# A change to a kernel

A Trainium2 kernel in raw Bass. Each change is traced through the code before it is run; then its result is given, and at the end why.

## The inputs

From the reference program:

~~~python
D_MODEL = 1024
BATCH = 1
SEQ = 256
DEPTH = 2
CTX_LEN = 256
GRID_W = 64
N_EVEN = (DEPTH + 1) // 2
N_ODD = DEPTH // 2
EPS = 1e-6
MLA_HEADS = 8
QK_NOPE = 64
QK_ROPE = 32
QK_HEAD = QK_NOPE + QK_ROPE
V_HEAD = 64
Q_LORA = 256
KV_LORA = 128
MLA_WIDTH = MLA_HEADS * V_HEAD
ROPE_BASE = 10000.0
ATTN_BLOCK = 128
S5_WIDTH = 512
S5_GROUP = 16
S5_GROUPS = S5_WIDTH // S5_GROUP
S5_STATE = 64
S5_MIN_STEP = 1e-3
S5_MAX_STEP = 1e-1
EVEN_IN = Q_LORA + KV_LORA + QK_ROPE + S5_WIDTH
EVEN_OUT = MLA_WIDTH + S5_WIDTH
HY_WIDTH = D_MODEL
FILT_EMB = 33
FILT_BANDS = (FILT_EMB - 1) // 2
FILT_HIDDEN = 64
SHORT_CONV = 3
HY_MIN_DECAY = -math.log(1e-2) / 1.5
HY_MAX_DECAY = -math.log(1e-2) / 0.3
N_EXPERTS = 64
TOP_K = 6
EXPERT_FF = 256
SHARED_FF = 256
ROUTE_SCALE = 2.5
MOE_BLOCK = 256
kernel_name = 'hybrid_mla_s5_hyena_moe_prefix_dit'
~~~

The reference program's inputs, by name, type and shape:

~~~text
x: float32 [1, 256, 1024]
c: float32 [1, 1024]
ctx: float32 [1, 256, 1024]
c_ctx: float32 [1024]
ada_w: float32 [2, 1024, 6144]
ada_b: float32 [2, 6144]
ev_w_in: float32 [1, 1024, 928]
mla_q_norm: float32 [1, 256]
mla_w_uq: float32 [1, 256, 768]
mla_kv_norm: float32 [1, 128]
mla_w_ukv: float32 [1, 128, 1024]
mla_q_qknorm: float32 [1, 96]
mla_k_qknorm: float32 [1, 96]
s5_lam_re: float32 [1, 2, 32, 64]
s5_lam_im: float32 [1, 2, 32, 64]
s5_log_step: float32 [1, 2, 32]
s5_b_re: float32 [1, 2, 32, 64, 16]
s5_b_im: float32 [1, 2, 32, 64, 16]
s5_c_re: float32 [1, 2, 32, 16, 64]
s5_c_im: float32 [1, 2, 32, 16, 64]
s5_d: float32 [1, 512]
s5_glu_w: float32 [1, 512, 512]
s5_glu_b: float32 [1, 512]
ev_w_out: float32 [1, 1024, 1024]
hy_w_in: float32 [1, 1024, 3072]
hy_conv_w: float32 [1, 3, 3072]
hy_conv_b: float32 [1, 3072]
hy_f_w1: float32 [1, 33, 64]
hy_f_b1: float32 [1, 64]
hy_f_w2: float32 [1, 64, 64]
hy_f_b2: float32 [1, 64]
hy_f_w3: float32 [1, 64, 2048]
hy_f_freq: float32 [1, 64]
hy_bias: float32 [1, 1024]
hy_w_out: float32 [1, 1024, 1024]
moe_router_w: float32 [2, 1024, 64]
moe_router_b: float32 [2, 64]
moe_w_gate: float32 [2, 64, 1024, 256]
moe_w_up: float32 [2, 64, 1024, 256]
moe_w_down: float32 [2, 64, 256, 1024]
moe_sh_gate: float32 [2, 1024, 256]
moe_sh_up: float32 [2, 1024, 256]
moe_sh_down: float32 [2, 256, 1024]
~~~

## The kernel

This version passes the check below. Parts that the changes do not touch are left out, as marked.

~~~python
import math
from contextlib import ExitStack
import numpy as np
import concourse.bass as bass
from concourse import mybir
F32 = mybir.dt.float32
U32 = mybir.dt.uint32
BF16 = mybir.dt.bfloat16
ALU = mybir.AluOpType
ACT = mybir.ActivationFunctionType
AX = mybir.AxisListType
P = 128
D = 1024
KD = D // P
L = 256
EPS = 1e-6
HEADS, NOPE, ROPE, VH = 8, 64, 32, 64
QKH = NOPE + ROPE
QL, KVL = 256, 128
G5, C5, N5 = 32, 16, 64
T5 = 8
NCH = 2 * L // T5
XCH = L // T5
NT5 = G5
GP = G5 // 2
TW = T5 * C5
# ... lines 27 to 31 left out
FH, FE = 64, 33
RING, FIRST_SLOT, SHARED = 6, 2, 1
# ... lines 34 to 41 stand in the diff
OV_SEL, OV_INDEX, OV_TURNED, OV_HIDDEN, OV_HIDDEN_TURNED, OV_ROWS, OVD = 2, 8, 10, 11, 12, 13, 13
OVP = 6
RPT = TOPK
WEXP = KD * FF * 2 + (FF // P) * D
ADC = 512
NADC = 2 * 6 * D // ADC
# ... lines 48 to 53 left out
    out, at = {}, 0
# ... lines 55 to 58 left out
COLS, NCOLS = offsets((("ada_b", 2 * 48 * 2), ("c", KD * 2), ("qn", 2), ("kvn", 1), ("qqk", 1), ("kqk", 1),
# ... lines 60 to 63 left out
CST, NCST = offsets((("ident", P), ("cos", L), ("sin", L), ("swap", QKH), ("eye16", C5), ("pick", 2 * HEADS - 1), ("fold", 2 * 10)))
MCST, NMCST = offsets((("tri", P), ("iota", S), ("iota_more", L - S), ("tok", 2), ("row", 2), ("beyond", 1)))
HCST, NHCST = offsets((("fc", 2 * L), ("fs", 2 * L), ("ic", 2 * L), ("is", 2 * L), ("decay", 2 * HYW), ("zemb", L)))
class Chain:
    def __init__(self, eng, semaphore, sem):
        self.eng, self.own, self.sem, self.n, self.counts = eng, semaphore, sem, 0, {}
    def __call__(self, ins):
        self.n += 1
        ins.then_inc(self.own, 1)
        self.eng.wait_ge(self.own, self.n)
    def then(self, ins, name):
        self.counts[name] = self.counts.get(name, 0) + 1
        ins.then_inc(self.sem(name), 1)
        self.eng.wait_ge(self.sem(name), self.counts[name])
def program(nc, A):
    with ExitStack() as ctx:
        sems = {}
        def sem(name):
            if name not in sems:
                sems[name] = ctx.enter_context(nc.semaphore(name))
            return sems[name]
        NAR = 53120
        ar = ctx.enter_context(nc.sbuf_tensor("arena", [P, NAR], F32))
        ps = ctx.enter_context(nc.psum_tensor("ps", [P, 8, 512], F32))
# ... lines 88 to 96 left out
        def at(a, width, rows=P):
            return ar[0:rows, a:a + width]
        r_cst, r_cols, r_x, r_h = region(NCST), region(NCOLS), region(KD * L), region(2 * KD * L)
        r_mod, r_ones, r_row, r_sc = region(192), region(P), region(1024), region(16)
        r_eps, r_st, r_flag, r_pad = region(1), region(34), region(2), region(3)
        r_free = top[0]
        ident = at(r_cst, P)
        ones = at(r_ones, P)
        def cst(name, rows=P):
# ... lines 106 to 109 left out
        def tiles(a, k, n, rows=P):
# ... lines 111 to 113 left out
        hX = tiles(r_h, KD, L)
        sqX = tiles(r_h + KD * L, KD, L)
        mod = at(r_mod, 192).rearrange("p (l j k m) -> p l j k m", l=2, j=6, k=KD)
# ... lines 117 to 123 stand in the diff
        ra, rb, rc, rd = region(8192), region(9216), region(4096), region(4096)
        re, rh, rf, rg = region(2048), region(NS5P), region(4096), region(2560)
        ri, rj, rk, rl = region(89 * NT5), region(512), region(2048), region(35 * 64)
        rz = region(KD * (4 * GROUP - 2))
# ... lines 128 to 134 stand in the diff
        qh = tiles(ra + 4096, HEADS, L, QKH)
        vt = tiles(ra + 6144, 4, 512)
        w_out = tiles(ra, KD, D)
        bm = at(rb, 4096).rearrange("p (b t r m) -> p b t r m", b=2, t=8, r=2)
# ... lines 139 to 142 left out
        ctr = at(rb + 4096, NT5 * 144).rearrange("p (g d j c) -> p g d j c", d=2, j=9, c=C5)
        ctn = at(rb + 4096 + NT5 * 144, NT5 * 144).rearrange("p (g d j c) -> p g d j c", d=2, j=9, c=C5)
        bt = at(rd, 4096).rearrange("p (b r t m) -> p b r t m", b=2, r=2, t=8)
        turn_tmp = tiles(rk, HEADS, L, QKH)
        kk = at(rg, 4 * 240).rearrange("p (i j c) -> p i j c", j=15, c=C5)
        toep = tiles(rd, G5, TW)
        bdr = at(re, NT5 * 32).rearrange("p (t m) -> p t m", m=32)
        bdi = at(re + NT5 * 32, NT5 * 32).rearrange("p (t m) -> p t m", m=32)
        U = tiles(rf, G5, NCH)
# ... lines 152 to 155 left out
        w_ukv = at(rg + 1536, 1024)
        ctab_tmp = at(rf, 8 * 144).rearrange("p (g j c) -> p g j c", g=8, j=9)
        att = tiles(r_row, 4, L)
        cx = tiles(rk, KD, L)
        kvl, krl, ql = at(rk, 512), at(rk + 512, 512, QKH), tiles(rk + 1024, 2, L)
# ... lines 161 to 171 stand in the diff
        def s5(name):
            a, w = S5P[name]
# ... lines 174 to 214 left out
        NR = 4
# ... lines 216 to 261 left out
        def scol(li, j, k, m=0):
            return mod[:, li, j, k, m:m + 1]
        score_bank = (0, 1, 5)
        def ada_chunk(pe, i):
            c = (i - FIRST) % GROUP
            if i == FIRST + GROUP:
                pe.wait_ge(sem("modc_ready"), 1)
            for half in range(2):
                pe.wait_ge(sem(f"ada_in{half}"), 16 * (i - FIRST + 1))
                for k in range(4):
                    a = 2 * (GROUP - 1 - c)
                    last = pe.matmul(ps[32 * k:32 * k + 2 * GROUP, 7, :], scz[:, 4 * half + k, a:a + 2 * GROUP], ada_half(i, half)[:, k],
                                     start=c == 0 and half == 0, stop=c == GROUP - 1 and half == 1, skip_group_check=True)
                last.then_inc(sem("ada_used" if half == 0 else "ada_mm"), 1)
        def ada_turn(pe, n):
            pe.wait_ge(sem("adrow_ready"), 2 + n)
            for j in range(4):
                last = pe.matmul(ps[:, 7, 2 * GROUP * j:2 * GROUP * (j + 1)], adline[:, j * P:(j + 1) * P], cst("fold"), start=True, stop=True)
            last.then_inc(sem("ada_turned"), 1)
# ... lines 281 to 283 left out
        def ada_copy(act, f, ch, n):
            act.wait_ge(sem("ada_turned"), 2 + n)
            c0 = 4 * (FIRST + GROUP * n)
            ch.then(f(modc[:, c0:c0 + 4 * GROUP].rearrange("p (c j) m -> p j c m", j=4),
                      ps[:, 7, 0:8 * GROUP].rearrange("p (j c m) -> p j c m", j=4, m=2), ACT.Copy), "modc_ready")
        def turned(act, f, ch, n):
# ... lines 290 to 301 stand in the diff
            def load(dst, src, name, n=16):
                sp.dma_start(dst, src).then_inc(sem(name), 16)
            def ada_load(i):
# ... lines 305 to 312 stand in the diff
                        sp.wait_ge(sem("ada_used" if half == 0 else "ada_mm"), i - FIRST if half == 0 else i)
                    load(ada_half(i, half), A["ada_w"][i][:, 4 * half:4 * half + 4], f"ada_in{half}")
# ... lines 315 to 327 left out
            sp.wait_ge(sem("u_evicted"), 4)
            load(scr["u_scr"].rearrange("(i p) t c -> p i (t c)", p=P), u_sb.rearrange("p i t c -> p i (t c)"), "uscr_out")
            sp.wait_ge(sem("uscr_out"), 16)
# ... lines 331 to 342 stand in the diff
            for t in range(T5):
# ... lines 344 to 356 stand in the diff
                load(rw, A["router_w"][li], "rw_in")
                load(at(rtb, NE), A["router_b"][li:li + 1].broadcast_to([P, NE]), "rw_in")
# ... lines 359 to 365 stand in the diff
                load(wring[:, slot_of(5)], A["w_experts"][li, 5], f"w_slot{slot_of(5)}")
                for e in range(RING, NE):
                    sp.wait_ge(sem("dn_mm"), li * NP + (e - RING) // 2 + 1)
                    load(wring[:, slot_of(e)], A["w_experts"][li, e], f"w_slot{slot_of(e)}")
                sp.wait_ge(sem("dn_mm"), (li + 1) * NP)
                def more(s, i):
# ... lines 372 to 380 stand in the diff
                if i >= 3:
                    sp.wait_ge(sem("hy_proj"), i - 2)
# ... lines 383 to 388 left out
            sp.wait_ge(sem("hy_proj"), 6)
            load(hyo, A["hy_w_out"], "hyo_in")
            moe_loads(1)
            for q in range(2):
                sp.wait_ge(sem("moe_x"), KD + 4 * (q + 1))
                load(A["out"][:, 4 * q:4 * q + 4], xT[:, 4 * q:4 * q + 4], "out_done")
            sp.wait_ge(sem("out_done"), 32)
        @block.gpsimd
        def _(pool):
# ... lines 398 to 403 stand in the diff
            pool.wait_ge(sem("kvl_evicted"), 2)
            pool.wait_ge(sem("proj_mm"), 7)
            ch.then(pool.tensor_copy(kh[NOPE:QKH], krl[NOPE:QKH].unsqueeze(1).broadcast_to([ROPE, HEADS, 2 * L])), "kr_copied")
# ... lines 407 to 417 left out
            pool.wait_ge(sem("est_ready"), 8)
# ... lines 419 to 421 left out
            a, b, src, n = pair_a, pair_b, tree, 16
            for out in (est[:, 0:8], tree[:, 0:4], est[:, 0:2], st[:, 2:3]):
# ... lines 424 to 430 left out
                src = out
# ... lines 432 to 435 left out
            pool.wait_ge(sem("combined"), 1)
            ch.then(pool.tensor_copy(stb, st[:, 1 + XCH:1:-1].rearrange("p s r (g d) -> p s r g d", d=2)[:, :, :, :, 1]), "scan_done")
            def moe_pool(li):
# ... lines 439 to 441 left out
                def stand(name, count):
                    pool.wait_ge(sem(name), count)
# ... lines 444 to 462 left out
        def _(pe):
            def mm(out, lhsT, rhs, start, stop, skip=False):
                return pe.matmul(out, lhsT, rhs, start=start, stop=stop, skip_group_check=skip)
# ... lines 466 to 469 left out
            def token_norms(first, bank, use):
# ... lines 471 to 475 left out
                pe.wait_ge(sem("rr_ready"), use + 1)
                for t in range(2):
# ... lines 478 to 487 stand in the diff
                        off = (2 * i + d) * TW
                        for b, tab in ((bdr, ctr), (bdi, ctn)):
                            for q in range(4):
                                g = 8 * half + 4 * i + q
                                last = mm(ps[32 * q:32 * q + 32, bank, off:off + TW], b[:, 2 * g + d],
                                          tab[:, g, d, j0:j0 + T5].rearrange("p j c -> p (j c)"), b is bdr, b is bdi)
# ... lines 494 to 510 stand in the diff
            for i in range(FIRST):
                pe.wait_ge(sem(f"ada_c{i}"), 16)
# ... lines 513 to 522 left out
            for bank, c0, m in ((0, QL, P), (1, QL + KVL - NOPE, QKH)):
# ... lines 524 to 528 left out
                last.then_inc(sem("proj_mm"), 1)
# ... lines 530 to 533 left out
            last.then_inc(sem("proj_mm"), 1)
            ada_chunk(pe, FIRST + 2)
            def proj_u(i):
                for k in range(KD):
                    last = mm(ps[:, 3 + i, :], w_in[:, k, UOFF + i * P:UOFF + (i + 1) * P], hT[:, k], k == 0, k == KD - 1)
                last.then_inc(sem("proj_mm"), 1)
# ... lines 540 to 559 left out
            for h in range(HEADS):
                for k in range(2):
                    last = mm(ps[0:QKH, 3 + h // 2, (h % 2) * L:(h % 2 + 1) * L], w_uq[:, k, h * QKH:(h + 1) * QKH], ql[:, k], k == 0, k == 1)
                if h % 2:
                    last.then_inc(sem("head_mm"), 1)
            pe.wait_ge(sem("kvl_normed"), 1)
            pe.wait_ge(sem("bm_evicted"), 8)
            for h in range(HEADS):
# ... lines 568 to 655 stand in the diff
                h, t = n // 2, n % 2
# ... lines 657 to 691 stand in the diff
                if n + 2 < 2 * HEADS:
                    scores(n + 2)
                pe.wait_ge(sem("prob_ready"), n + 1)
                if n >= 2:
                    pe.wait_ge(sem("pT_ready"), n - 1)
# ... lines 697 to 721 stand in the diff
                    mm(ps[:, j // 2, (j % 2) * L:(j % 2 + 1) * L], w_out[:, k, j * P:(j + 1) * P], att[:, k], j % 2 == 0 and k == 0, False, skip=True)
            pe.wait_ge(sem("z_ready"), 2)
# ... lines 724 to 733 left out
            def moe_pe(li):
                def turn(out, in_, one, first):
                    return mm(out, in_, one, True, True) if first else pe.transpose(out, in_, one)
                def gate_up_half(n, k0):
                    for k in range(k0, k0 + 4):
                        for g in range(2):
                            rows = slice(g * S, (g + 1) * S)
# ... lines 741 to 769 left out
                def find_tokens(q):
                    pe.wait_ge(sem("sel_ready"), li * (NE // SG) + q + 1)
                    for e in range(SG * q, SG * q + SG):
                        rows = slice((e % 2) * S, (e % 2 + 1) * S)
# ... lines 774 to 801 left out
                for n in range(NP):
# ... lines 803 to 830 left out
                    for c in range(2):
                        for f in range(2):
                            for g in range(2):
                                rows = slice(g * S, (g + 1) * S)
# ... lines 835 to 942 left out
        def _(act):
            ch = Chain(act, sem("act_chain"), sem)
            def f(out, in_, func, **kw):
                return act.activation(out, in_, func, **kw)
# ... lines 947 to 949 left out
            def rms(bank, n, count, name, rows=P, width=D, out=None):
                act.wait_ge(sem(name), count)
# ... lines 952 to 967 left out
            for k in range(KD):
                f(hT[:, k, L:2 * L], hT[:, k, L:2 * L], ACT.Identity, scale=scol(0, 1, k), bias=scol(0, 0, k)).then_inc(sem("h_x"), 1)
            act.wait_ge(sem("proj_mm"), 1)
            ch.then(f(kvl, ps[:, 0, :], ACT.Copy), "kvl_evicted")
            act.wait_ge(sem("proj_mm"), 2)
            ch.then(f(krl, ps[0:QKH, 1, :], ACT.Copy), "kvl_evicted")
            act.wait_ge(sem("proj_mm"), 3)
# ... lines 975 to 977 left out
            def u_evict(i):
                act.wait_ge(sem("proj_mm"), 4 + i)
                ch.then(f(u_sb[:, i], ps[:, 3 + i, :].rearrange("p (c t) -> p t c", t=T5), ACT.Copy), "u_evicted")
# ... lines 981 to 989 stand in the diff
            ch.then(rms(1, 512, 3, "norm_mm", width=KVL), "rms_ready")
# ... lines 991 to 994 left out
            for n in range(4, 8):
                b_evict(n)
            def square_head(n):
                if n >= 3:
                    act.wait_ge(sem("rot_mm"), n - 2)
                src = qh[:, 2 * n:2 * n + 2].rearrange("p h t -> p (h t)") if n < 4 else kh[:, n - 4]
                ch.then(f(sqh[:, n % 3], src, ACT.Square), "sq_head")
            for b in range(4):
                act.wait_ge(sem("head_mm"), b + 1)
                ch.then(f(qh[:, 2 * b:2 * b + 2].rearrange("p h t -> p (h t)"), ps[0:QKH, 3 + b, :], ACT.Copy), "qh_evicted")
                if b < 3:
                    square_head(b)
            for h in range(HEADS):
# ... lines 1008 to 1050 stand in the diff
                    act.wait_ge(sem("pT_mm"), n - 2)
# ... lines 1052 to 1064 stand in the diff
                ch.then(f(yT.rearrange("p i t c -> p i (t c)")[:, j], ps[:, 5 + j // 2, (j % 2) * L:(j % 2 + 1) * L], ACT.Sigmoid, bias=col("glub", j)), "glu_sig")
            def square_as_added(name, count):
                f(at(r_pad + 2, 1), at(r_eps, 1), ACT.Sqrt)
                for k in range(KD):
                    act.wait_ge(sem(name), count + k + 1)
                    f(sqX[:, k], xT[:, k], ACT.Square).then_inc(sem("squared"), 1)
            def shifted(li, use, jsh):
                for k in range(KD):
                    act.wait_ge(sem("hx_scaled"), KD * use + k + 1)
                    f(hX[:, k], hX[:, k], ACT.Identity, bias=scol(li, jsh, k)).then_inc(sem("hx_ready"), 1)
            def moe_act(li):
# ... lines 1076 to 1087 left out
                def turned_rows(n):
                    act.wait_ge(sem("tx_mm"), li * NP + n + 1)
                    f(xgT[:, n % 2, 0:4].rearrange("p k t -> p (k t)"), ps[:, DN, :], ACT.Copy).then_inc(sem("xt_act"), 1)
                turned_rows(0)
                for n in range(NP):
# ... lines 1093 to 1099 left out
                    f(yb[:, 0, 512:], ps[:, DN + 1, :], ACT.Copy).then_inc(sem("y_act"), 1)
# ... lines 1101 to 1110 left out
            for i in range(6):
# ... lines 1112 to 1114 left out
                for hb in range(2):
                    ins = f(pp[:, i % 2, 2 * hb:2 * hb + 2].rearrange("p i t -> p (i t)"), ps[:, 2 * (1 - i % 2) + hb, :], ACT.Copy)
# ... lines 1117 to 1138 left out
        def _(dve):
            ch = Chain(dve, sem("dve_chain"), sem)
            tt, ts, stt = dve.tensor_tensor, dve.tensor_scalar, dve.scalar_tensor_tensor
            M, AD, SU = ALU.mult, ALU.add, ALU.subtract
# ... lines 1143 to 1219 left out
            for g2 in range(2):
                rows = slice(g2 * N5, (g2 + 1) * N5)
                ch(dve.tensor_copy(bdr[rows, :, g2 * C5:(g2 + 1) * C5], fb[rows, 0]))
                ch(dve.tensor_copy(bdi[rows, :, g2 * C5:(g2 + 1) * C5], fb[rows, 1]))
            def b_tables(q):
                if q >= 2:
                    dve.wait_ge(sem("bt_turned"), 4 * (q - 1))
                for d in range(2):
# ... lines 1228 to 1240 left out
                    ins = tt(o[1], o[1], bt_tmp, AD)
# ... lines 1242 to 1245 left out
            def chunk_table(i):
# ... lines 1247 to 1265 left out
                else:
                    ins = stt(q.rearrange("p g j c -> p g (j c)"), q.rearrange("p g j c -> p g (j c)"), -1.0,
# ... lines 1268 to 1285 left out
                ch(dve.tensor_copy(td4[32 * q:32 * q + 32], td[:, :, q]))
            dve.wait_ge(sem("qrms"), 1)
# ... lines 1288 to 1294 stand in the diff
                ch(dve.tensor_copy(kk[:, gs, 8:15], src[:, :, 0, 1:8]))
            ch.then(tt(kk[:, :, 7], kk[:, :, 7], td4, AD), "kk_ready")
            turning = (4, 5, 6, 0)
            for b in range(4):
                dve.wait_ge(sem("rot_mm"), 12 + b + 1)
                v = qh[:, 2 * b:2 * b + 2].rearrange("p h t -> p (h t)")
                ch.then(stt(v, v, col("qqk", rows=QKH), ps[0:QKH, turning[b], :], M, M), "qh_normed")
            dve.wait_ge(sem("qrms"), 2)
            ch.then(dve.reciprocal(rkq[:, 0:2 * L], rkq[:, 0:2 * L]), "kh_normed")
            def rope(first, v):
                for b in range(4):
                    dve.wait_ge(sem("rot_mm"), first + b + 1)
# ... lines 1307 to 1311 left out
            for h in range(HEADS):
                dve.wait_ge(sem("rot_mm"), 20 + h + 1)
                ch.then(stt(kh[:, h], kh[:, h], col("kqk", rows=QKH), ps[0:QKH, turning[h % 4], :], M, M), "kh_normed")
            rope(28, kh[:, :, L:2 * L])
            def pair_step(out, state, flipped, add, n):
                t1, t2 = wide[:, 0:n], out
                a, b = (v.unsqueeze(1).broadcast_to([P, n, 2, NT5]) for v in (A8, B8))
                ch(tt(t1, a, state, M))
                ch(tt(t1, t1, add, AD))
                ch(tt(t2, b, flipped, M))
                return tt(out, t2, t1, AD)
            for n in range(2 * HEADS + 1):
# ... lines 1324 to 1327 left out
                if n >= 1:
                    k = n - 1
# ... lines 1330 to 1346 stand in the diff
                    dve.wait_ge(sem("glu_mm"), 4)
                ch.then(tt(zT[:, j], zT[:, j], yT.rearrange("p i t c -> p i (t c)")[:, j], M), "s5_out")
# ... lines 1349 to 1355 left out
            def moe_dve(li):
# ... lines 1357 to 1400 left out
                def one_hots(b, e):
                    for t in range(2):
                        ins = tt(selg[:, b, t], mcst("iota").unsqueeze(1).broadcast_to([P, SG, S]),
                                 pos[:, t, e:e + SG].unsqueeze(2).broadcast_to([P, SG, S]), ALU.is_equal)
                    ins.then_inc(sem("sel_ready"), 1)
                def tables(a, n, done):
                    tab = ps[:, 2 if a == 0 else 1, NR * a:NR * (a + n)].rearrange("p (e c) -> p e c", c=NR)
# ... lines 1408 to 1578 left out
def hyena_constants():
# ... lines 1580 to 1585 left out
    C, S = np.cos(w).astype(np.float32), np.sin(w).astype(np.float32)
# ... lines 1587 to 1589 left out
    put("is", tiles_of(np.ascontiguousarray(S.T) / np.float32(L)))
# ... lines 1591 to 1609 left out
    def put(name, v, rows=P):
# ... lines 1611 to 1670 left out
~~~

## The check

Each version is built for the chip and then run in the instruction-level simulator with its race detector on. The run must end, and the outputs must be finite and agree with the reference within bounds. A version can fail by a data race, a semaphore race, a deadlock, NaN or inf, wrong values, a read of memory that it has not written, or a refusal by the build. The simulator fills memory that was never written with NaN and refuses most reads of bytes that still belong to an earlier tile.

## Change 1, to the kernel above

~~~diff
--- before.py
+++ after.py
@@ -34,8 +34,8 @@
 S = 64
 NP = NE // 2
 FIRST, GROUP = 4, 10
-SECOND, THIRD, FILL_AT, OUT_AT = 9, 12, 15, 21
-CTAB_STEPS, ODD_AT = 24, 9
+SECOND, FILL_AT, OUT_AT = 9, 14, 22
+CTAB_STEPS = 24
 SG = 8
 GD = 3
 GU, HT, DN, ACC = 0, 1, 2, 4
@@ -117,7 +117,7 @@
         modc = at(r_mod, 192).rearrange("p (c m) -> p c m", m=2)
         sc = at(r_sc, 16).rearrange("p (k m) -> p k m", m=2)
         adrow = at(r_row, ADC)
-        rkq = at(r_row, 3 * L, HEADS)
+        rkq = at(r_row, 3 * L)
         rsx = at(r_row, 512)
         rr = at(r_st + 2, 2)
         stx = at(r_row + 512, 512)
@@ -128,7 +128,7 @@
         scz = tiles(rz, KD, 4 * GROUP - 2)
         ada_first = [tiles(a, KD, ADC) for a in (rb, rb + 4096, rc, rd)]
         def ada_half(i, half):
-            a = rb if i < SECOND else r_h if i < THIRD else re
+            a = rb if i < SECOND else re
             return tiles(a + half * 4 * ADC, 4, ADC)
         w_in = tiles(ra, KD, EVIN)
         kh = tiles(ra, HEADS, 2 * L, QKH)
@@ -161,11 +161,12 @@
         pT = at(rk, 2048).rearrange("p (b k t) -> p b k t", b=2, k=4)
         glu_w = tiles(rk, 4, 512)
         st = at(rl, 35 * 64).rearrange("p (s r t) -> p s r t", r=2, t=NT5)
+        pick2 = at(rl, 33, QKH)
         fb_tmp = at(rl + 128, 512).rearrange("p (t c) -> p t c", c=C5)
         sql = tiles(rl + 640, 2, 512)
         sqh = tiles(rl + 640, 3, 512, QKH)
         est = at(r_h, 4096).rearrange("p (s r t) -> p s r t", r=2, t=NT5)
-        ys = at(r_h, G5 * TW, XCH).rearrange("p (i t g c) -> p i t g c", i=4, t=T5, c=C5)
+        ys = at(r_h, 1024).rearrange("p (t g c) -> p t g c", t=T5, c=C5)
         stb = at(ri, XCH * NT5).rearrange("p (s r g) -> p s r g", r=2, g=GP)
         yT = at(rl, 1024).rearrange("p (i t c) -> p i t c", i=4, t=T5)
         zT = tiles(ri + 1024, 4, L)
@@ -290,12 +291,15 @@
             h, t = n // 2, n % 2
             act.wait_ge(sem("pT_mm"), n + 1)
             if h >= 2:
-                act.wait_ge(sem("pv_mm"), h - 1)
+                act.wait_ge(sem("pv_mm"), h // 2)
             ch.then(f(pT[:, h % 2, :, t * P:(t + 1) * P], ps[:, 2 + n % 2, :].rearrange("p (k q) -> p k q", k=4), ACT.Copy), "pT_ready")
-        def attend_out(dve, ch, h):
-            dve.wait_ge(sem("pv_mm"), h + 1)
-            rows = slice((h % 2) * VH, (h % 2 + 1) * VH)
-            ch.then(dve.tensor_copy(att[rows, h // 2], ps[rows, 4, 0:L]), "att_ready")
+        def attend_out(dve, ch, p):
+            dve.wait_ge(sem("pv_mm"), p + 1)
+            ch.then(dve.tensor_copy(att[:, p], ps[:, 4, 0:L]), "att_ready")
+        def est_done(b):
+            return (13, 14, 19, 20, 21, 22, 23, 24)[b]
+        def head_tile(h, of_keys):
+            return (h % 4, h // 4) if of_keys else (h // 2, h % 2)
         block = ctx.enter_context(nc.Block())
         @block.sync
         def _(sp):
@@ -305,8 +309,6 @@
                 if i == FIRST:
                     sp.wait_ge(sem("ada_mm"), 1)
                 elif i == SECOND:
-                    sp.wait_ge(sem("proj_mm"), 7)
-                elif i == THIRD:
                     sp.wait_ge(sem("kk_mm"), 2)
                 for half in range(2):
                     if i > FIRST:
@@ -331,12 +333,11 @@
             sp.wait_ge(sem("ctab_ready"), 1)
             for t in range(T5):
                 load(U[t * C5:(t + 1) * C5], scr["u_scr"][:, t].rearrange("(g p) c -> p g c", p=C5), "U_in")
-            for i in range(SECOND, THIRD):
-                ada_load(i)
+            ada_load(SECOND)
             sp.wait_ge(sem("kk_ready"), 1)
             for q in range(4):
                 load(scr["k_scr"].rearrange("r (i q) n -> r i q n", q=4)[:, :, q], kk[32 * q:32 * q + 32].rearrange("p i j c -> p i (j c)"), "kscr_out")
-            for i in range(THIRD, FILL_AT):
+            for i in range(SECOND + 1, FILL_AT):
                 ada_load(i)
             sp.wait_ge(sem("kscr_out"), 64)
             sp.wait_ge(sem("bt_turned"), 16)
@@ -344,13 +345,16 @@
                 for g2 in range(2):
                     load(toep[t * C5:(t + 1) * C5].rearrange("p (g b) m -> p g b m", b=2)[:, :, g2],
                          scr["k_scr"][g2 * C5:(g2 + 1) * C5, :, (T5 - 1 - t) * C5:(2 * T5 - 1 - t) * C5], "toep_in")
-            for i in range(FILL_AT, NADC):
+                if t == 3:
+                    ada_load(FILL_AT)
+            for i in range(FILL_AT + 1, OUT_AT + 1):
                 ada_load(i)
-            sp.wait_ge(sem("pv_mm"), HEADS)
+            sp.wait_ge(sem("pv_mm"), HEADS // 2)
             load(w_out, A["ev_w_out"], "wout_in")
             load(glu_w, A["glu_w"], "glu_in")
-            def first_experts(li):
-                for e in range(4):
+            ada_load(OUT_AT + 1)
+            def first_experts(li, experts):
+                for e in experts:
                     load(wring[:, slot_of(e)], A["w_experts"][li, e], f"w_slot{slot_of(e)}")
             def moe_loads(li):
                 sp.wait_ge(sem("x_mixed"), KD * (li + 1))
@@ -359,7 +363,7 @@
                 load(at(r_mc, NMCST), A["mcst"], "rw_in")
                 load(wring[:, SHARED], A["w_shared"][li], "w_shared")
                 if li == 1:
-                    first_experts(li)
+                    first_experts(li, range(4))
                 sp.wait_ge(sem("idx_ready"), 2 * li + 2)
                 load(wring[:, slot_of(4)], A["w_experts"][li, 4], f"w_slot{slot_of(4)}")
                 sp.wait_ge(sem("sh_down"), li + 1)
@@ -372,9 +376,10 @@
                     sp.wait_ge(sem(f"ov_d{li}"), i * OVD + OVD * NE * (s - 1) + 1)
                     sp.dma_start(wring[:, 0], A["w_experts"][li, i]).then_inc(sem(f"ov_w{li}"), 16)
                 overflow(li, sp, more)
-            sp.wait_ge(sem("y_mm"), G5 // 4)
+            sp.wait_ge(sem("y_mm"), 1)
+            first_experts(0, (0, 1, 3))
             sp.wait_ge(sem("ada_mm"), NADC)
-            first_experts(0)
+            first_experts(0, (2,))
             moe_loads(0)
             sp.wait_ge(sem("moe_x"), KD)
             for i in range(6):
@@ -398,6 +403,8 @@
             ch = Chain(pool, sem("pool_chain"), sem)
             ch.then(pool.memset(ones, 1.0), "ones_ready")
             pads, ov_pad = at(r_pad, 1), at(r_pad + 1, 1)
+            ch(pool.memset(pick2, 0.0))
+            ch.then(pool.memset(pick2[:, 1:2], 1.0), "ones_ready")
             A8, B8 = tiles(tmp5, 2, NT5), tiles(tmp5 + 64, 2, NT5)
             t1, t2 = tiles(tmp5 + 128, 2, NT5), tiles(tmp5 + 192, 2, NT5)
             tt = pool.tensor_tensor
@@ -478,10 +485,12 @@
                     last = mm(ps[:, bank, L + t * P:L + (t + 1) * P], rr[:, t:t + 1].broadcast_to([P, P]), ident, True, True)
                 last.then_inc(sem("norm_mm"), 1)
             def chunk_kernels(half):
-                bank = (2, 1)[half]
+                bank = (0, 3)[half]
                 if half == 0:
                     pe.wait_ge(sem("ctab_ready"), 1)
-                    pe.wait_ge(sem("kh_evicted"), HEADS)
+                    pe.wait_ge(sem("qrms"), 1)
+                else:
+                    pe.wait_ge(sem("vt_evicted"), 1)
                 for i in range(2):
                     for d in range(2):
                         j0 = 0 if d == 0 else 1
@@ -494,17 +503,15 @@
                 last.then_inc(sem("kk_mm"), 1)
             def b_piece(n):
                 q, r, hb = n // 4, n // 2 % 2, n % 2
-                if n >= 8:
-                    pe.wait_ge(sem("bm_evicted"), n)
-                elif n >= 2:
+                if 2 <= n < 8:
                     pe.wait_ge(sem("bm_evicted"), n - 1)
                 pe.wait_ge(sem("bt_ready"), q + 1)
                 for t in range(4):
-                    last = pe.transpose(ps[:, 3 if n >= 8 else 2 * (n % 2), t * P:(t + 1) * P], bt[:, q % 2, r, hb * 4 + t], ident)
+                    last = pe.transpose(ps[:, 1 + n % 2 if n >= 8 else 2 * (n % 2), t * P:(t + 1) * P], bt[:, q % 2, r, hb * 4 + t], ident)
                 last.then_inc(sem("bt_turned"), 1)
             pe.wait_ge(sem("sc_ready"), 1)
             pe.wait_ge(sem("small_in"), 32)
-            pe.wait_ge(sem("ones_ready"), 1)
+            pe.wait_ge(sem("ones_ready"), 2)
             pe.wait_ge(sem("squared"), 2)
             sum_squares(hT, 0, 512).then_inc(sem("norm_mm"), 1)
             pe.wait_ge(sem("cleared"), 3)
@@ -568,88 +575,92 @@
                 if h >= 3:
                     pe.wait_ge(sem("kh_evicted"), h - 2)
                 mm(ps[0:NOPE, h % 3, :], w_ukv[:, h * P:h * P + NOPE], kvl, True, True).then_inc(sem("head_mm"), 1)
-            ada_chunk(pe, SECOND)
-            def pick(h):
-                return at(r_cst + CST["pick"][0] + HEADS - 1 - h, HEADS, QKH)
-            pe.wait_ge(sem("kh_evicted"), HEADS - 1)
-            for h in range(HEADS):
-                if h % 2 == 0:
-                    pe.wait_ge(sem("sq_head"), h // 2 + 1)
-                last = mm(ps[0:HEADS, 0, 0:L], pick(h), sqh[:, h // 2 % 3, (h % 2) * L:(h % 2 + 1) * L], h == 0, h == HEADS - 1)
-                if h % 2:
-                    last.then_inc(sem("rot_mm"), 1)
-            for t in range(4):
-                pe.wait_ge(sem("qh_evicted"), t + 1)
-                mm(ps[:, 3 + t, :], kvl[:, t * P:(t + 1) * P],
-                   w_ukv.rearrange("p (h n) -> p h n", h=HEADS)[:, :, NOPE:P], True, True).then_inc(sem("head_mm"), 1)
-            ada_chunk(pe, SECOND + 1)
-            chunk_kernels(0)
-            chunk_kernels(1)
-            ada_chunk(pe, SECOND + 2)
-            pe.wait_ge(sem("vt_evicted"), 4)
-            for h in range(HEADS):
-                pe.wait_ge(sem("sq_head"), 4 + h + 1)
-                mm(ps[0:HEADS, 3, :], pick(h), sqh[:, (4 + h) % 3], h == 0, h == HEADS - 1).then_inc(sem("rot_mm"), 1)
-            def over_features(o, h, a, n):
-                return mm(o, ident[0:HEADS, h:h + 1].broadcast_to([HEADS, QKH]), rkq[:, a:a + n], True, True)
-            turning = (4, 5, 6, 0)
-            pe.wait_ge(sem("qh_normed"), 1)
-            for b in range(4):
-                for h in (2 * b, 2 * b + 1):
-                    last = over_features(ps[0:QKH, turning[b], (h % 2) * L:(h % 2 + 1) * L], h, 2 * L, L)
-                last.then_inc(sem("rot_mm"), 1)
-            ada_chunk(pe, THIRD)
             def estimates(b):
-                if b >= 2:
-                    pe.wait_ge(sem("est_ready"), b - 1)
                 q, r = b // 2, b % 2
                 for t in range(8):
                     for g2 in range(2):
                         last = mm(ps[g2 * N5:(g2 + 1) * N5, 1 + b % 2, t * NCH:(t + 1) * NCH], bm[:, q % 2, t, r, g2 * N5:(g2 + 1) * N5],
                                   U[:, 2 * ((8 * q + t) // 2) + g2], True, True)
                 last.then_inc(sem("head_mm"), 1)
-            def spread_keys(h):
-                if h < 4:
-                    pe.wait_ge(sem("rope_done"), h + 1)
-                else:
-                    pe.wait_ge(sem("kh_normed"), 1 + h - 3)
-                over_features(ps[0:QKH, turning[h % 4], :], h, 0, 2 * L).then_inc(sem("rot_mm"), 1)
+            def head_sum(h, bank, n, src, of_keys):
+                q, row = head_tile(h, of_keys)
+                return mm(ps[32 * q:32 * q + 32, bank, 0:n], pick2[:, 1 - row:33 - row], src, row == 0, row == 1)
+            def over_features(o, h, a, n, of_keys):
+                q, row = head_tile(h, of_keys)
+                rows = slice(32 * q, 32 * q + HEADS)
+                return mm(o, ident[rows, 32 * q + row:32 * q + row + 1].broadcast_to([HEADS, QKH]), rkq[rows, a:a + n], True, True)
+            turning = (4, 5, 6, 0)
+            pe.wait_ge(sem("U_in"), 16 * T5)
+            pe.wait_ge(sem("kh_evicted"), HEADS)
+            estimates(0)
+            for h in (0, 2, 1, 3, 4, 6, 5, 7):
+                if h % 4 == 0:
+                    pe.wait_ge(sem("sq_head"), h // 2 + 2)
+                last = head_sum(h, 0, L, sqh[:, h // 2 % 3, (h % 2) * L:(h % 2 + 1) * L], False)
+                if h % 2:
+                    last.then_inc(sem("rot_mm"), 1)
+            estimates(1)
+            for t in range(4):
+                pe.wait_ge(sem("qh_evicted"), t + 1)
+                mm(ps[:, 3 + t, :], kvl[:, t * P:(t + 1) * P],
+                   w_ukv.rearrange("p (h n) -> p h n", h=HEADS)[:, :, NOPE:P], True, True).then_inc(sem("head_mm"), 1)
+            pe.wait_ge(sem("est_ready"), 1)
+            estimates(2)
+            pe.wait_ge(sem("est_ready"), 2)
+            estimates(3)
+            pe.wait_ge(sem("est_ready"), 3)
+            b_piece(8)
+            chunk_kernels(0)
+            chunk_kernels(1)
+            pe.wait_ge(sem("est_ready"), 4)
+            b_piece(9)
+            pe.wait_ge(sem("vt_evicted"), 4)
+            pe.wait_ge(sem("qh_normed"), 1)
             pe.wait_ge(sem("kk_ready"), 1)
-            pe.wait_ge(sem("U_in"), 16 * T5)
-            estimates(0)
-            estimates(1)
-            pe.wait_ge(sem("qrms"), 2)
-            b_piece(8)
-            estimates(2)
-            b_piece(9)
-            estimates(3)
+            for h in (0, 2, 4, 6, 1, 3, 5, 7):
+                last = over_features(ps[0:QKH, turning[h // 2], (h % 2) * L:(h % 2 + 1) * L], h, 2 * L, L, False)
+                if h % 2:
+                    last.then_inc(sem("rot_mm"), 1)
+            pe.wait_ge(sem("bm_evicted"), 9)
             b_piece(10)
+            pe.wait_ge(sem("bm_evicted"), 10)
+            b_piece(11)
+            for h in range(HEADS):
+                pe.wait_ge(sem("sq_head"), 4 + h + 1)
+                head_sum(h, 3, 2 * L, sqh[:, (4 + h) % 3], True).then_inc(sem("rot_mm"), 1)
+            pe.wait_ge(sem("bm_evicted"), 11)
+            estimates(4)
+            pe.wait_ge(sem("bm_evicted"), 12)
+            estimates(5)
             pe.wait_ge(sem("qh_normed"), 1 + 4)
             for b in range(4):
                 mm(ps[0:QKH, turning[b], :], cst("swap", QKH), qh[:, 2 * b:2 * b + 2].rearrange("p h t -> p (h t)"), True, True).then_inc(sem("rot_mm"), 1)
-            b_piece(11)
-            ada_chunk(pe, THIRD + 1)
+            pe.wait_ge(sem("est_ready"), 5)
+            b_piece(12)
+            pe.wait_ge(sem("est_ready"), 6)
+            b_piece(13)
+            ada_chunk(pe, SECOND)
+            pe.wait_ge(sem("bm_evicted"), 13)
+            b_piece(14)
+            pe.wait_ge(sem("bm_evicted"), 14)
+            b_piece(15)
             pe.wait_ge(sem("kh_normed"), 1)
-            spread_keys(0)
-            spread_keys(1)
-            b_piece(12)
-            spread_keys(2)
-            spread_keys(3)
-            b_piece(13)
-            estimates(4)
-            b_piece(14)
-            estimates(5)
-            b_piece(15)
-            ada_turn(pe, 0)
+            for h in range(4):
+                pe.wait_ge(sem("rope_done"), h + 1)
+                over_features(ps[0:QKH, turning[h], :], h, 0, 2 * L, True).then_inc(sem("rot_mm"), 1)
+            pe.wait_ge(sem("bm_evicted"), 15)
+            estimates(6)
+            pe.wait_ge(sem("bm_evicted"), 16)
+            estimates(7)
             for h in range(4, HEADS):
-                spread_keys(h)
-            ada_chunk(pe, THIRD + 2)
-            pe.wait_ge(sem("bm_evicted"), 16)
-            estimates(6)
-            estimates(7)
+                pe.wait_ge(sem("kh_normed"), 1 + h - 3)
+                over_features(ps[0:QKH, turning[h - 4], :], h, 0, 2 * L, True).then_inc(sem("rot_mm"), 1)
+            ada_chunk(pe, SECOND + 1)
             pe.wait_ge(sem("kh_normed"), 1 + HEADS)
             for b in range(4):
                 mm(ps[0:QKH, turning[b], :], cst("swap", QKH), kh[:, 2 * b:2 * b + 2, L:2 * L], True, True).then_inc(sem("rot_mm"), 1)
+            for i in range(SECOND + 2, FILL_AT):
+                ada_chunk(pe, i)
             pe.wait_ge(sem("rope_done"), 10)
             pe.wait_ge(sem("est_ready"), 8)
             def scores(n):
@@ -657,35 +668,31 @@
                 if n >= 3:
                     pe.wait_ge(sem("exp_done"), n - 2)
                 mm(ps[:, score_bank[n % 3], :], qh[:, h, t * P:(t + 1) * P], kh[:, h], True, True).then_inc(sem("scores_done"), 1)
-            def attend(h):
-                pe.wait_ge(sem("pT_ready"), 2 * h + 2)
-                if h >= 2:
-                    pe.wait_ge(sem("att_ready"), h - 1)
-                o = ps[(h % 2) * VH:(h % 2 + 1) * VH, 4, 0:L]
+            def attend(p):
+                pe.wait_ge(sem("pT_ready"), 4 * p + 4)
+                if p >= 1:
+                    pe.wait_ge(sem("att_ready"), p)
                 for k in range(4):
-                    last = mm(o, vt[:, k, h * VH:(h + 1) * VH], pT[:, h % 2, k], k == 0, k == 3)
+                    for h in (2 * p, 2 * p + 1):
+                        rows = slice((h % 2) * VH, (h % 2 + 1) * VH)
+                        last = mm(ps[rows, 4, 0:L], vt[:, k, h * VH:(h + 1) * VH], pT[:, h % 2, k], k == 0, k == 3)
                 last.then_inc(sem("pv_mm"), 1)
-            def s5_outputs(j):
-                if j == 0:
-                    pe.wait_ge(sem("scan_done"), 2)
-                    pe.wait_ge(sem("toep_in"), 16 * 2 * T5)
-                if j >= 4 and j % 2 == 0:
-                    pe.wait_ge(sem("y_evicted"), j - 2)
-                def out_of(g):
-                    c0 = (g % 8 // 2) * TW
-                    return ps[0:XCH, 3 + 2 * (j // 2 % 2) + g % 2, c0:c0 + TW]
-                for g0 in (4 * j, 4 * j + 2):
-                    for g in (g0, g0 + 1):
-                        mm(out_of(g), U[:, g, XCH:2 * XCH], toep[:, g], True, False)
-                    for d in range(2):
-                        j0 = 1 - d
-                        for r, tab in ((0, ctr), (1, ctn)):
-                            for g in (g0, g0 + 1):
-                                rows = slice((g % 2) * N5, (g % 2 + 1) * N5)
-                                states = st[rows, 2:2 + XCH, r, g // 2 * 2] if d == 0 else stb[rows, :, r, g // 2]
-                                last = mm(out_of(g), states,
-                                          tab[rows, g // 2, d, j0:j0 + T5].rearrange("p j c -> p (j c)"), False, d == 1 and r == 1)
-                last.then_inc(sem("y_mm"), 1)
+            def s5_outputs(p):
+                def out_of(i, g):
+                    return ps[XCH * i:XCH * (i + 1), 3 + g % 2, p * TW:(p + 1) * TW]
+                pair = (2 * p, 2 * p + 1)
+                for g in pair:
+                    for i in range(4):
+                        mm(out_of(i, g), U[:, 8 * i + g, XCH:2 * XCH], toep[:, 8 * i + g], True, False)
+                for d in range(2):
+                    j0 = 1 - d
+                    for r, tab in ((0, ctr), (1, ctn)):
+                        for i in range(4):
+                            for g in pair:
+                                rows, gp = slice((g % 2) * N5, (g % 2 + 1) * N5), (8 * i + g) // 2
+                                states = st[rows, 2:2 + XCH, r, 2 * gp] if d == 0 else stb[rows, :, r, gp]
+                                last = mm(out_of(i, g), states, tab[rows, gp, d, j0:j0 + T5].rearrange("p j c -> p (j c)"), False, d == 1 and r == 1)
+                return last
             scores(0)
             scores(1)
             for n in range(2 * HEADS):
@@ -697,25 +704,27 @@
                 for k in range(4):
                     last = pe.transpose(ps[:, 2 + n % 2, k * P:(k + 1) * P], prob[:, n % 3, k * P:(k + 1) * P], ident)
                 last.then_inc(sem("pT_mm"), 1)
-                if n % 2 == 0:
-                    if n >= 2:
-                        attend(n // 2 - 1)
-                elif FILL_AT + n // 2 < OUT_AT:
+                if n == 0:
+                    ada_turn(pe, 0)
+                elif n % 2:
                     ada_chunk(pe, FILL_AT + n // 2)
-            attend(HEADS - 1)
+                elif n % 4 == 0:
+                    attend(n // 4 - 1)
+            attend(HEADS // 2 - 1)
+            ada_chunk(pe, OUT_AT)
             pe.wait_ge(sem("pT_ready"), 2 * HEADS)
-            pe.wait_ge(sem("att_ready"), HEADS)
-            for j in range(G5 // 4):
-                s5_outputs(j)
-                if j % 2 and j < G5 // 4 - 1:
-                    ada_chunk(pe, OUT_AT + j // 2)
+            pe.wait_ge(sem("att_ready"), HEADS // 2)
+            pe.wait_ge(sem("scan_done"), 2)
+            pe.wait_ge(sem("toep_in"), 16 * 2 * T5)
+            for p in range(4):
+                last = s5_outputs(p)
+            last.then_inc(sem("y_mm"), 1)
+            ada_chunk(pe, OUT_AT + 1)
+            pe.wait_ge(sem("y_evicted"), 2)
+            for t in range(T5):
+                last = pe.transpose(ps[:, 5 + t // 4, (t % 4) * P:(t % 4 + 1) * P], ys[:, t].rearrange("p g c -> p (g c)"), ident)
+            last.then_inc(sem("yT_mm"), 1)
             ada_turn(pe, 1)
-            pe.wait_ge(sem("y_evicted"), 8)
-            for i in range(4):
-                for t in range(T5):
-                    last = pe.transpose(ps[:, 5 + i // 2, (i % 2) * L + t * XCH:(i % 2) * L + (t + 1) * XCH],
-                                        ys[:, i, t].rearrange("p g c -> p (g c)"), ident[0:XCH, 0:XCH])
-            last.then_inc(sem("yT_mm"), 1)
             pe.wait_ge(sem("wout_in"), 16)
             for j in range(KD):
                 for k in range(4):
@@ -981,9 +990,9 @@
             def b_evict(n):
                 q, r, hb = n // 4, n // 2 % 2, n % 2
                 if q >= 2:
-                    act.wait_ge(sem("head_mm"), 16 + 2 * (q - 2) + 2)
+                    act.wait_ge(sem("head_mm"), est_done(2 * (q - 2) + r))
                 act.wait_ge(sem("bt_turned"), n + 1)
-                ch.then(f(bm[:, q % 2, 4 * hb:4 * hb + 4, r], ps[:, 3 if n >= 8 else 2 * (n % 2), :].rearrange("p (t m) -> p t m", t=4), ACT.Copy), "bm_evicted")
+                ch.then(f(bm[:, q % 2, 4 * hb:4 * hb + 4, r], ps[:, 1 + n % 2 if n >= 8 else 2 * (n % 2), :].rearrange("p (t m) -> p t m", t=4), ACT.Copy), "bm_evicted")
             u_evict(0)
             u_evict(1)
             ch.then(rms(3, L, 2, "norm_mm", width=QL, out=rsx[:, 0:L]), "rms_ready")
@@ -1008,43 +1017,41 @@
                 act.wait_ge(sem("head_mm"), 4 + h + 1)
                 ch.then(f(kh[0:NOPE, h], ps[0:NOPE, h % 3, :], ACT.Copy), "kh_evicted")
             square_head(3)
-            act.wait_ge(sem("rot_mm"), 4)
-            ch.then(f(rkq[:, 2 * L:3 * L], ps[0:HEADS, 0, 0:L], ACT.Sqrt, scale=1.0 / QKH, bias=at(r_eps, 1, HEADS)), "qrms")
-            for t in range(4):
-                act.wait_ge(sem("head_mm"), 12 + t + 1)
-                ch.then(f(vt[:, t], ps[:, 3 + t, :], ACT.Copy), "vt_evicted")
-            act.wait_ge(sem("kr_copied"), 1)
-            for n in range(HEADS):
-                square_head(4 + n)
-            act.wait_ge(sem("rot_mm"), 12)
-            ch.then(f(rkq[:, 0:2 * L], ps[0:HEADS, 3, :], ACT.Sqrt, scale=1.0 / QKH, bias=at(r_eps, 1, HEADS)), "qrms")
             def est_evict(b):
-                act.wait_ge(sem("head_mm"), 16 + b + 1)
+                act.wait_ge(sem("head_mm"), est_done(b))
                 r, g0 = b % 2, (b // 2) * 8
                 src = ps[:, 1 + b % 2, :].rearrange("p (g d c) -> p g d c", d=2, c=NCH)
                 dst = est[:, :, r, g0:g0 + 8].rearrange("p s (g d) -> p g d s", d=2)
                 ch(f(dst[:, :, 0], src[:, :, 0], ACT.Copy))
                 ch(f(dst[:, :, 1, 0:XCH], src[:, :, 1, XCH - 1::-1], ACT.Copy))
                 ch.then(f(dst[:, :, 1, XCH:NCH], src[:, :, 1, NCH - 1:XCH - 1:-1], ACT.Copy), "est_ready")
+            def head_rms(out, bank, n, count):
+                act.wait_ge(sem("rot_mm"), count)
+                ch.then(f(out, ps[:, bank, 0:n], ACT.Sqrt, scale=1.0 / QKH, bias=at(r_eps, 1)), "qrms")
             est_evict(0)
+            head_rms(rkq[:, 2 * L:3 * L], 0, L, 4)
             est_evict(1)
-            b_evict(8)
+            for t in range(4):
+                act.wait_ge(sem("head_mm"), est_done(1) + t + 1)
+                ch.then(f(vt[:, t], ps[:, 3 + t, :], ACT.Copy), "vt_evicted")
             est_evict(2)
-            b_evict(9)
             est_evict(3)
-            b_evict(10)
-            b_evict(11)
-            b_evict(12)
+            act.wait_ge(sem("kr_copied"), 1)
+            for n in range(4, 7):
+                square_head(n)
+            for n in range(8, 12):
+                b_evict(n)
+            for n in range(7, 12):
+                square_head(n)
+            head_rms(rkq[:, 0:2 * L], 3, 2 * L, 12)
+            est_evict(4)
+            est_evict(5)
+            for n in range(12, 16):
+                b_evict(n)
+            est_evict(6)
+            est_evict(7)
             act.wait_ge(sem("uscr_out"), 16)
             ada_evict(act, f, ch, 0)
-            b_evict(13)
-            est_evict(4)
-            b_evict(14)
-            est_evict(5)
-            b_evict(15)
-            ada_copy(act, f, ch, 0)
-            est_evict(6)
-            est_evict(7)
             for n in range(2 * HEADS):
                 act.wait_ge(sem("max_done"), n + 1)
                 if n >= 3:
@@ -1052,13 +1059,15 @@
                 ch.then(f(prob[:, n % 3], ps[:, score_bank[n % 3], :], ACT.Exp, scale=QKH ** -0.5, bias=at(r_st + n, 1), accum_out=at(r_st + 16 + n, 1)), "exp_done")
                 if n >= 1:
                     turned(act, f, ch, n - 1)
+                if n == 1:
+                    ada_copy(act, f, ch, 0)
             turned(act, f, ch, 2 * HEADS - 1)
             ada_evict(act, f, ch, 1)
             ada_copy(act, f, ch, 1)
             act.wait_ge(sem("yT_mm"), 1)
             for b in range(2):
-                ins = f(zT[:, 2 * b:2 * b + 2].rearrange("p i (c t) -> p i t c", t=T5),
-                        ps[:, 5 + b, :].rearrange("p (i t c) -> p i t c", i=2, t=T5), ACT.Gelu_apprx_tanh)
+                ins = f(zT.rearrange("p i (c t) -> p t i c", t=T5)[:, 4 * b:4 * b + 4],
+                        ps[:, 5 + b, :].rearrange("p (t i c) -> p t i c", t=4, i=4), ACT.Gelu_apprx_tanh)
                 ch.then(ins, "z_ready")
             for j in range(4):
                 act.wait_ge(sem("glu_mm"), j // 2 * 2 + 2)
@@ -1288,7 +1297,7 @@
             ch.then(dve.reciprocal(rkq[:, 2 * L:3 * L], rkq[:, 2 * L:3 * L]), "qh_normed")
             for half in range(2):
                 dve.wait_ge(sem("kk_mm"), half + 1)
-                src = ps[:, (2, 1)[half], :].rearrange("p (i d j c) -> p i d j c", d=2, j=T5, c=C5)
+                src = ps[:, (0, 3)[half], :].rearrange("p (i d j c) -> p i d j c", d=2, j=T5, c=C5)
                 gs = slice(2 * half, 2 * half + 2)
                 ch(dve.tensor_copy(kk[:, gs, 0:8], src[:, :, 1]))
                 ch(tt(kk[:, gs, 7], kk[:, gs, 7], src[:, :, 0, 0], AD))
@@ -1330,17 +1339,15 @@
                     dve.wait_ge(sem("exp_done"), k + 1)
                     ch(dve.reciprocal(at(r_st + 33, 1), at(r_st + 16 + k, 1)))
                     ch.then(ts(prob[:, k % 3], prob[:, k % 3], at(r_st + 33, 1), None, M), "prob_ready")
-                if n >= 4 and n % 2 == 0:
-                    attend_out(dve, ch, (n - 4) // 2)
-                if n == ODD_AT:
-                    dve.wait_ge(sem("scan_done"), 1)
-                    ch.then(pair_step(st[:, 3:2 + XCH:2], st[:, 2:2 + XCH:2], st[:, 2:2 + XCH:2, ::-1], est[:, XCH:NCH:2], XCH // 2), "combined")
-            attend_out(dve, ch, HEADS - 1)
-            for i in range(4):
-                dve.wait_ge(sem("y_mm"), 2 * i + 2)
-                for b in range(2):
-                    ch.then(dve.tensor_copy(ys[:, i].rearrange("p t (q b) c -> p b q t c", b=2)[:, b],
-                                            ps[0:XCH, 3 + 2 * (i % 2) + b, :].rearrange("p (q t c) -> p q t c", t=T5, c=C5)), "y_evicted")
+                if n >= 6 and n % 4 == 2:
+                    attend_out(dve, ch, (n - 6) // 4)
+            dve.wait_ge(sem("scan_done"), 1)
+            ch.then(pair_step(st[:, 3:2 + XCH:2], st[:, 2:2 + XCH:2], st[:, 2:2 + XCH:2, ::-1], est[:, XCH:NCH:2], XCH // 2), "combined")
+            attend_out(dve, ch, HEADS // 2 - 1)
+            dve.wait_ge(sem("y_mm"), 1)
+            for b in range(2):
+                ch.then(dve.tensor_copy(ys.rearrange("p t (q b) c -> p b q t c", b=2)[:, b],
+                                        ps[:, 3 + b, :].rearrange("p (q t c) -> p q t c", t=T5, c=C5)), "y_evicted")
             for j in range(4):
                 dve.wait_ge(sem("glu_sig"), j + 1)
                 if j == 0:
~~~

### Trace

1. The hunks, in order.
 - Constants: `SECOND, FILL_AT, OUT_AT` become 9, 14, 22; `THIRD` and `ODD_AT` go.
 - `rkq` covers 128 partitions. `ada_half` uses `rb`, then `re`. New `pick2` lies at `rl`; `ys` takes another shape.
 - `turned` and `attend_out` count `pv_mm` by head pair. New: `est_done`, `head_tile`.
 - SP: order of the ada, toep and expert loads.
 - Pool: two memsets of `pick2`.
 - PE: `chunk_kernels` moves to banks 0 and 3, `b_piece` 8 to 15 to banks 1 and 2. The middle section (estimates, head sums, spreads on `rot_mm`) is reordered, and so are `attend` and `s5_outputs`.
 - ACT: `b_evict`, `est_evict`, `square_head` and `head_rms` are reordered, and the z eviction has a new layout.
 - DVE: banks of the kernel sums, attention outputs by pair, `ys` evicted in two copies.

2. Chunk coverage. Do all 24 ada chunks run? PE runs 9, 10, 11 to 13, then `FILL_AT + n // 2` for odd n (14 to 21), 22 and 23. SP loads 9, 10 to 13, 14 at t == 3, 15 to 22, then 23. Loads and uses agree. Chunk 14 waits for `modc_ready` 1. `ada_turn(pe, 0)` is issued at n = 0, and ACT copies at n == 1 after an exp that does not need chunk 14. No cycle there.

3. `pick2`. Columns 0..32 of `rl` overlap `st`, but not `fb_tmp` (+128) or `sqh` (+640). PE waits for `ones_ready` 2, so both memsets are complete. The pool waits for `est_ready` 8 before its scan, and that eviction follows the key sums in PE order. Row 0 uses columns 1..32, with the one in output row 0. Row 1 uses columns 0..31, with the one in output row 1. The unused rows get zeros, hence sqrt(eps) and finite reciprocals. The operand is sound.

4. `head_mm` numbers. Query heads give 4 and key heads give 12. Then come estimates(0) 13, (1) 14, values 15 to 18, estimates(2) 19, (3) 20, and 21 to 24. `est_done` returns `(13, 14, 19, 20, 21, 22, 23, 24)`, which matches. `b_evict(8)` waits for 13, `b_evict(12)` for 19 and `b_evict(15)` for 20; each follows the last read of its part of `bm`.

5. Banks. `b_piece(8)` writes bank 1 after `est_ready` 3, and `b_piece(9)` writes bank 2 after `est_ready` 4. `chunk_kernels(0)` writes bank 0 after `qrms` 1, and `chunk_kernels(1)` writes bank 3 after `vt_evicted` 1. DVE's reads of banks 0 and 3 end by `kk_ready`, which PE waits for before the query spread. These are ordered.

6. `rot_mm` in PE's new issue order.
 - Query sums: order 0, 2, 1, 3, 4, 6, 5, 7, increment when `h % 2`: 1 to 4.
 - Query spread: `for h in (0, 2, 4, 6, 1, 3, 5, 7)` with `last.then_inc(sem("rot_mm"), 1)` for odd h: 5 to 8.
 - Key sums: `head_sum(h, 3, 2 * L, ...).then_inc(sem("rot_mm"), 1)`: 9 to 16.
 - Query swap: 17 to 20. Key spreads: 21 to 28. Key swaps: 29 to 32.
 The previous code had key sums at 5 to 12 and the query spread at 13 to 16. Are all consumers renumbered?

7. DVE's query norm is outside the diff: `dve.wait_ge(sem("rot_mm"), 12 + b + 1)`, so 13 to 16. The spread has finished by 8, so this waits longer than needed but is safe. Does it deadlock? Value 16 needs the key squares, which do not depend on `qh_normed` 2 to 5. No cycle. Later values, 20 + h + 1 and 28 + b + 1, agree with step 6.

8. ACT's squares. `square_head(n)` waits for `rot_mm` n - 2 and writes `sqh[:, n % 3]`.
 - n = 3: slot 0, waits for 1, when heads 0 and 1 are summed. Sound.
 - n = 6: slot 0, waits for 4, when heads 6 and 7 are summed. Sound.
 - n = 7: slot 1 holds key head 0, written by n = 4. The wait is for 5, now reached by the query spread. The reader of slot 1 is key sum 0, whose increment is 9.
 Does another line order them? ACT first runs `b_evict(11)`, which waits for `bt_turned` 12. PE issues `b_piece(11)` just before key sum 0, so that value shows only that the transposes finished. Key sum 0 needs `sq_head` 5, given by n = 4, and not the square of n = 7. Nothing orders ACT's write of slot 1 against PE's read of it.
 - n = 11: slot 2, waits for 9. Slot 2 holds key head 4 from n = 8, summed at 13. The same gap.

9. The root of the key sums. `head_rms(rkq[:, 0:2 * L], 3, 2 * L, 12)` waits for `rot_mm` 12 and reads `ps[:, 3, 0:512]` on all four quadrants. By step 6, 12 means key head 3 is summed. `head_tile` puts heads 4 to 7 in row 1 of quadrants 0 to 3, as `start=False` writes to bank 3, increments 13 to 16. The earlier `square_head(11)` only requires 9. So PE's writes to bank 3 have no order against this ACT read. The Trainium skill's PSUM page states that a TensorE write and a ScalarE read in one bank × quadrant at once raise a collision. An early read would also miss the sums of heads 4 to 7. DVE's `qrms` 2 does not help, since it follows the read.

10. Does PE's queue order help? PSUM writes land in issue order among matmuls, but the race is between two engines, and semaphores alone order those. The PE waits in the key loop are `sq_head` 4 + h + 1, which are met by squares issued before `head_rms`. They hold back no write until after ACT's read.

11. The rest. `turned` waits for `pv_mm` h // 2: h = 2 and 3 need 1, and slots 0 and 1 belonged to pair 0. `attend(p)` uses two quadrant pairs of bank 4 with their own starts, and waits for `att_ready` p. DVE writes `ys` after `y_mm` 1, when PE is past all reads of `est`'s successors. The location of `td4` beside the earlier load into `re` is in left-out lines. `ada_evict`'s own waits are left out as well.

12. Weighing. The spread moved ahead of the key sums, while ACT's counts 5 to 9 and 12 still belong to the other order. The first meeting is `square_head(7)` against key sum 0 on `sqh` slot 1. The second is the square root's read of bank 3 against key sums 4 to 7. Both lack an ordering on every schedule, and neither blocks the run. Wrong values could follow, but the race detector should report first. The forecast is a data race.

Verdict before the run: it fails with a data race (chance of passing: 4 in 100).

### Result

The version failed with a data race.

~~~text
RaceCondition: Single-core race (core 0)
WRITE(arena) without proper synchronization with prior op READ(arena) which is PE instruction #372, but this WRITE is only synchronized with PE instructions through #371.
Prior Instruction I-1854 :  PE Matmult wait:S[sq_head]>=5 out=[dt.float32@ps_set+1536:[[4096, 32], [1, 512]]] in=[dt.float32@arena_set+51679:[[53120, 96], [1, 512]], dt.float32@arena_set+50528:[[53120, 96], [1, 32]]] start_tensor_calc=True stop_tensor_calc=False tile_size=(128, 32) tile_position=(0, 0)  update:S[rot_mm]++1
Current Instruction I-8698 : ACT Activation wait:S[rot_mm]>=5 out=[dt.float32@arena_set+51679:[[53120, 96], [1, 512]]] in=[dt.float32@arena_set+10207:[[53120, 96], [1, 512]], 0, 1, 0] func=ActivationFunctionType.Square  update:S[sq_head]++1
~~~

## Trying a fix

Step 8 found this: I-8698, waiting for rot_mm 5, is ACT's square into sqh slot 1; I-1854 is key sum 0, waiting for sq_head 5. Squares 7 to 11 must wait for n + 2, and step 9's root for 16. Step 7's DVE waits hold.

~~~diff
--- before.py
+++ after.py
@@ -1006,5 +1006,5 @@
             def square_head(n):
                 if n >= 3:
-                    act.wait_ge(sem("rot_mm"), n - 2)
+                    act.wait_ge(sem("rot_mm"), n - 2 if n < 7 else n + 2)
                 src = qh[:, 2 * n:2 * n + 2].rearrange("p h t -> p (h t)") if n < 4 else kh[:, n - 4]
                 ch.then(f(sqh[:, n % 3], src, ACT.Square), "sq_head")
@@ -1044,5 +1044,5 @@
             for n in range(7, 12):
                 square_head(n)
-            head_rms(rkq[:, 0:2 * L], 3, 2 * L, 12)
+            head_rms(rkq[:, 0:2 * L], 3, 2 * L, 16)
             est_evict(4)
             est_evict(5)
~~~

Squares 7 to 11 now wait for 9 to 13, the sums that read their slots, and the root waits for all eight key sums. Key sum h needs only square h + 4, so no cycle forms: square 11 waits for key sum 4, which needs square 8. The main risk is a second fault that the first hid, such as the earlier load into re beside td4 or the expert loads, whose regions are partly left out. A pass is the likelier outcome. Chance of passing: 77 in 100.

The patched version passed the check.

The pass confirms the two ACT counts together; the root's count was not run alone, and the patched version was not run on a chip. The patch cures the race: `n + 2` and 16 name the last reader and the last writer, with no more order than that. It gives up no part of the change. DVE's `12 + b + 1` still holds the query norms behind key sums 4 to 7. That is safe but more than they need; `4 + b + 1` would name the query spreads that they read.

## Why change 1 failed

A slot that one engine reuses after another has read it needs a wait that cannot be met before its last reader is done, and a read of a bank that another engine writes needs one that cannot be met before the last writer of the quadrants it reads is done; this comes from the code and, for the slot, the message. Before the change the key sums were 5 to 12, so `n - 2` and 12 named the right instructions. A chip would be exposed too: nothing else orders ACT's write with PE's read.

The trace in hindsight. Step 8 decided it, on the numbering of step 6, and the message names the slot 1 pair that step 8 predicted. It also bears out that `bt_turned` 12 does not order the two, since that increment comes before key sum 0.

Step 9's second fault was not reported, because the run stopped first. The patched version does not have it, as its root waits for 16, but no run showed that fault by itself. Step 11 left `td4` and the waits of `ada_evict` open because their lines are left out; the verdict did not rest on them, and the patched version passed without a change to them.

To carry over. When a change reorders groups of instructions that increment one shared counting semaphore, renumber every increment and compare each consumer's count, also in functions the diff leaves alone, with the last reader of the slot or the last writer of the bank it guards.
